# A change to a kernel

A Trainium2 kernel in raw Bass. Each change is traced through the code before it is run; then its result is given, and at the end why.

## The inputs

From the reference program:

~~~python
D_MODEL = 1024
BATCH = 1
SEQ = 256
DEPTH = 2
PLE_DIM = 256
N_EVEN = (DEPTH + 1) // 2
N_ODD = DEPTH // 2
D_FF = 2816
NORM_EPS = 1e-6
LN_EPS = 1e-5
GM_CHUNK = 128
GM_HEADS = 8
GM_HEAD_DIM = 128
GM_WIDTH = GM_HEADS * GM_HEAD_DIM
SSD_HEAD_DIM = 64
SSD_HEADS = 16
SSD_INNER = SSD_HEADS * SSD_HEAD_DIM
SSD_GROUPS = 2
SSD_STATE = 128
SSD_CONV = 4
SSD_CHUNK = 128
SSD_CONV_CH = SSD_INNER + 2 * SSD_GROUPS * SSD_STATE
HYB_IN = 2 * GM_WIDTH + SSD_INNER + SSD_CONV_CH + SSD_HEADS
HYB_OUT = GM_WIDTH + SSD_INNER
MLA_HEADS = 16
MLA_NOPE = 128
MLA_ROPE = 64
MLA_V = 128
MLA_Q_LORA = 256
MLA_KV_LORA = 128
MLA_QK = MLA_NOPE + MLA_ROPE
MLA_IN = MLA_Q_LORA + MLA_KV_LORA + MLA_ROPE
ROPE_BASE = 10000.0
ATTN_BLOCK = 128
kernel_name = "hybrid_gmlp_ssd_mla_macaron"
~~~

The reference program's inputs, by name, type and shape:

~~~text
x: float32 [1, 256, 1024]
p: float32 [2, 1, 256, 256]
positions: int32 [1, 256]
ffn1_pre_g: float32 [2, 1024]
ffn1_w_in: float32 [2, 1024, 5632]
ffn1_w_down: float32 [2, 2816, 1024]
ffn1_post_g: float32 [2, 1024]
mix_pre_g: float32 [2, 1024]
mix_post_g: float32 [2, 1024]
ffn2_pre_g: float32 [2, 1024]
ffn2_w_in: float32 [2, 1024, 5632]
ffn2_w_down: float32 [2, 2816, 1024]
ffn2_post_g: float32 [2, 1024]
ple_pre_g: float32 [2, 1024]
ple_w_gate: float32 [2, 1024, 1024]
ple_w_proj: float32 [2, 256, 1024]
ple_post_g: float32 [2, 1024]
hyb_w_in: float32 [1, 1024, 4624]
gm_ln_g: float32 [1, 1024]
gm_ln_b: float32 [1, 1024]
gm_w_s: float32 [1, 8, 128, 128]
gm_b_s: float32 [1, 8, 128]
ssd_conv_w: float32 [1, 4, 1536]
ssd_conv_b: float32 [1, 1536]
ssd_dt_bias: float32 [1, 16]
ssd_a_log: float32 [1, 16]
ssd_d: float32 [1, 16]
ssd_norm_g: float32 [1, 1024]
hyb_w_out: float32 [1, 2048, 1024]
mla_w_in: float32 [1, 1024, 448]
mla_q_norm_g: float32 [1, 256]
mla_kv_norm_g: float32 [1, 128]
mla_w_uq: float32 [1, 256, 3072]
mla_w_ukv: float32 [1, 128, 4096]
mla_w_out: float32 [1, 2048, 1024]
~~~

## The kernel

This version passes the check below. Parts that the changes do not touch are left out, as marked.

~~~python
from contextlib import ExitStack
import numpy as np
import concourse.bass as bass
from concourse import mybir
D = 1024
SEQ = 256
P = 128
D_FF = 2816
PLE = 256
BANK = 512
UNIT = 2048
RING = 5
KT = D // P
EPS = 1e-6
# ... lines 15 to 20 left out
HEADS = 16
NOPE, ROPE, VD = 128, 64, 128
Q_LORA, KV_LORA = 256, 128
# ... lines 24 to 28 left out
def hybrid_trunk(nc, stages, a, out):
# ... lines 30 to 39 left out
    with ctx:
        base = 16512
        at = [base]
        def place(name, shape, dt=f32, offset=None):
            size = int(np.prod(shape[1:])) * (2 if dt == bf16 else 4)
            if offset is None:
                offset = at[0]
                at[0] += (size + 31) // 32 * 32
            return nc.alloc_sbuf_tensor_at(name, shape, dt, offset=offset)
# ... lines 49 to 54 left out
        c_at = at[0]
# ... lines 56 to 63 left out
        ident = place("ident", [P, P])
# ... lines 65 to 68 left out
        cosT = place("cosT", [P, 2, ROPE // 2])
        sinT = place("sinT", [P, 2, ROPE // 2])
# ... lines 71 to 89 left out
        PS = ctx.enter_context(nc.psum_tensor("PS", [P, 8, BANK], f32))
        A, B, C, T = 0, 1, 2, 3
# ... lines 92 to 94 left out
        def sem(name):
            if name not in sems:
                sems[name] = ctx.enter_context(nc.semaphore(name))
            return sems[name]
# ... lines 99 to 105 left out
        def link(eng, name, ins):
            chains[name] += 1
            ins.then_inc(sem(name), 1)
            eng.wait_ge(sem(name), chains[name])
# ... lines 110 to 115 left out
        def split_hi(act, n):
# ... lines 117 to 119 left out
            act.activation(WH[:, n % RING, :], raw[:, n % RING, :], ACT.Copy).then_inc(sem("w_hi"), 1)
        def split_lo(dve, n):
# ... lines 122 to 124 left out
            dve.tensor_tensor(WL[:, n % RING, :], raw[:, n % RING, :], WH[:, n % RING, :],
                              ALU.subtract).then_inc(sem("w_lo"), 1)
        def splitter(eng, split):
            done = [0]
            def split_to(n):
                while done[0] <= n:
                    split(eng, done[0])
                    done[0] += 1
# ... lines 133 to 139 left out
        def tok(t):
            return slice(t * P, (t + 1) * P)
# ... lines 142 to 152 left out
        def wide(pe, n, t, bank, xh, xl, kt, start, stop, done=None, middle=None):
# ... lines 154 to 167 left out
        def col(s, t, what):
            c = (2 * s + t) * 8 + what
            return stat[:, c:c + 1]
        SQ, RS = 0, 1
# ... lines 172 to 183 left out
        def post_square(act, s, t):
# ... lines 185 to 187 left out
            for b in range(2):
# ... lines 189 to 194 left out
                elif stages[s][0] == "mla":
                    act.wait_ge(sem("ml_sq"), 2)
                else:
                    act.wait_ge(sem("pre_sq"), 2 * s + 2)
                act.activation(junk[:, half(b)], src, ACT.Square, scale=1.0 / 32 / post_factor(s),
                               accum_out=col(s, t, POST_SQ + b)).then_inc(sem("post_sq"), 1)
# ... lines 201 to 205 left out
        def pre_square(act, s, t):
            h_ready(act, s, t)
            if t:
                act.wait_ge(sem("pre_sq"), 2 * s + 1)
                if stages[s][0] == "mla":
                    act.wait_ge(sem("ml_sq"), 1)
# ... lines 212 to 215 left out
        def inverse_rms(pool, s, t):
            pool.wait_ge(sem("pre_sq"), 2 * s + t + 1)
            link(pool, "pool_chain", pool.tensor_scalar(col(s, t, RS), col(s, t, SQ), 1.0, EPS, ALU.mult, ALU.add))
            if stages[s][0] == "ffn":
                link(pool, "pool_chain", pool.tensor_scalar(col(s, t, POST_EPS), col(s, t, RS),
                                                            EPS / post_factor(s) ** 2, None, ALU.mult))
            pool.tensor_tensor(col(s, t, RS), col(s, t, RS), nhalf[:, 0:1], ALU.pow).then_inc(sem("pre_rs"), 1)
# ... lines 223 to 241 left out
        def update_h(dve, s, t, b):
            dve.wait_ge(sem("post_y"), 4 * s + 2 * t + b + 1)
            dve.scalar_tensor_tensor(h[:, t, half(b)], hn[:, t, half(b)], col(s, t, POST_RS), h[:, t, half(b)],
                                     ALU.mult, ALU.add).then_inc(sem("h_new"), 1)
# ... lines 246 to 285 left out
        def x_high(act, s, t, halves=(0, 1)):
            for a_ in halves:
                act.wait_ge(sem("x_tr"), 4 * s + 2 * t + a_ + 1)
                act.activation(x_half(XH, t, a_), x_psum(s, t, a_), ACT.Copy).then_inc(sem("x_hi"), 1)
# ... lines 290 to 294 left out
        def first_x_high(act, t, a_):
# ... lines 296 to 298 left out
            for q in range(4):
                kt = 4 * a_ + q
                ins = act.activation(XH[:, kt, tok(t)], PS[:, x_bank(0, t, a_), q * P:(q + 1) * P], ACT.Copy,
                                     scale=qg_cols[:, kt:kt + 1])
# ... lines 303 to 310 left out
        def load_table(act, func):
            act.activation(mark[:, 4:5], nhalf[:, 0:1], func)
# ... lines 313 to 329 left out
        def first_part_hi(act, n, part):
            act.wait_ge(sem(f"w_part{2 * n + part}"), 16)
            act.activation(unit_part(WH, n, part), unit_part(raw, n, part), ACT.Copy).then_inc(sem("w_part_hi"), 1)
# ... lines 333 to 500 left out
        def ffn_mult(dve, f, n):
            for t in range(2):
                ffn_product_done(dve, "up", f, t, n)
                dve.wait_ge(sem("silu"), 2 * f + t + 1)
                dve.tensor_tensor(act_h[:, t, :], PS[:, (C, A)[t], :], sg[:, t, :], ALU.mult).then_inc(sem("acted"), 1)
# ... lines 506 to 509 left out
        def ffn_high(act, f):
            act.wait_ge(sem("h_tr"), f + 1)
            act.activation(h_tile(HH), h_bank(), ACT.Copy).then_inc(sem("h_hi"), 1)
        def ffn_low(dve, f):
            dve.wait_ge(sem("h_hi"), f + 1)
            dve.tensor_tensor(h_tile(HL), h_bank(), h_tile(HH), ALU.subtract).then_inc(sem("h_lo"), 1)
        def rs_row_act(act, f):
            act.wait_ge(sem("rs_tr"), f + 1)
            act.activation(rs_row[:, :], PS[:, 6, 0:SEQ], ACT.Copy).then_inc(sem("rs_there"), 1)
# ... lines 519 to 536 left out
        def block_high(act, f, v):
            act.wait_ge(sem("b_act"), block_count(f, v))
            act.activation(BH[:, v % SLOTS, :], actb[:, v % 2, :], ACT.Copy).then_inc(sem("b_hi"), 1)
# ... lines 540 to 543 left out
        def ffn_act(act, s, done, split_to):
# ... lines 545 to 561 left out
            for p in range(8):
# ... lines 563 to 572 left out
                if p == 6 and s + 1 < NS and stages[s + 1][0] == "ple":
                    act.wait_ge(sem("p_loaded"), 16 * (stages[s + 1][1] + 1))
                    act.activation(p_hi[:, :, :], p_raw[:, :, :], ACT.Copy).then_inc(sem("p_hi"), 1)
# ... lines 576 to 641 left out
        def ple_sigmoid(act, s, t, b):
# ... lines 643 to 648 left out
            act.activation(gsb[:, t, half(b)], PS[:, n, :], ACT.Sigmoid, scale=col(s, t, RS)).then_inc(sem("ple_sig"), 1)
# ... lines 650 to 699 left out
        CW, CB, BS = smc(0, 48), smc(48, 12), smc(60, 8)
# ... lines 701 to 726 left out
        def hyb_pe(pe, s):
# ... lines 728 to 810 left out
            def transpose_out(src, t, done):
                for q in range(8):
                    ins = pe.transpose(PS[:, CT + q // 4, (q % 4) * P:(q % 4 + 1) * P],
                                       src[:, t, q * P:(q + 1) * P], ident[:, :])
                ins.then_inc(sem(done), 1)
            def out_unit(j, t):
                if j == 0:
                    pe.wait_ge(sem("hy_mixv"), t + 1)
                    pe.wait_ge(sem("hy_yalo"), t + 1)
                if j == 4:
                    pe.wait_ge(sem("hy_ylo"), t + 1)
                wide(pe, u + 18 + j, t, 4 + 2 * t, CH, CL, 2 * j, j == 0, j == 7, "out_done" if j == 7 else None,
                     middle=next_x(pe, s) if (j, t) == (7, 1) else None)
# ... lines 824 to 831 left out
            for kt in range(KT):
                ins = product(pe, PS[0:HEADS, P1, 0:SEQ], dt_hi[:, kt, :], dt_lo[:, kt, :], XH[:, kt, :], XL[:, kt, :],
# ... lines 834 to 837 left out
            for t in range(2):
                ins = pe.transpose(PS[:, P1, t * HEADS:(t + 1) * HEADS], dtT[:, tok(t)], ident[0:HEADS, 0:HEADS])
# ... lines 840 to 844 left out
            pe.matmul(PS[:, C, 0:32], tri[:, :], DA, start=True, stop=True)
            pe.matmul(PS[:, C, 32:48], tri[:, P - 1:P].broadcast_to([P, P]), DA[:, 0:HEADS], start=True, stop=True)\
# ... lines 847 to 855 left out
            for g in range(2):
                pe.transpose(PS[:, C, g * P:(g + 1) * P], cx[:, 8 + g, 3:3 + P], ident[:, :])
# ... lines 858 to 881 left out
            out_unit(0, 0)
            diagonal(0, 1)
            transpose_ya(1)
            out_unit(1, 0)
            out_unit(0, 1)
            cumulated(1, 0)
            out_unit(1, 1)
            cumulated(1, 1)
            out_unit(2, 0)
# ... lines 891 to 901 left out
            out_unit(2, 1)
            transpose_y(0)
            out_unit(3, 0)
            out_unit(3, 1)
            transpose_y(1)
            for j, t in lagged(range(4, 8)):
                out_unit(j, t)
        def hyb_act(act, s, done, split_to):
            u = first[s]
            def evacuate(idx):
                act.wait_ge(sem("w_used"), u + 2 * idx + 2)
                if idx in XBC:
                    if idx:
                        act.wait_ge(sem("hy_trx"), idx)
                    dst, f = xt[:, :, :], ACT.Copy
                elif idx in Z:
                    dst, f = zs[:, :, (idx - 3) * BANK:(idx - 2) * BANK], ACT.Silu
                elif idx in V:
                    dst, f = vt[:, :, (idx - 5) * BANK:(idx - 4) * BANK], ACT.Gelu_apprx_tanh
                else:
                    if idx == 8:
                        act.wait_ge(sem("hy_trx"), 3)
                    dst, f = ug[:, idx - 7, :, :], ACT.Gelu_apprx_tanh
                if idx == 0:
                    act.wait_ge(sem("pre_rs"), 2 * s + 2)
                for t in range(2):
                    ins = act.activation(dst[:, t, :], PS[:, PAIR[idx] + t, :], f, scale=col(s, t, RS))
                ins.then_inc(sem("hy_ev"), 1)
            def first_tap(j):
# ... lines 931 to 935 left out
                for q in range(4):
                    c = 4 * j + q
                    ins = act.activation(ca[:, q, :], cx[:, c, 0:SEQ], ACT.Identity, bias=CB[:, c:c + 1],
                                         scale=CW[:, 4 * c:4 * c + 1])
# ... lines 940 to 943 left out
            def decay(n):
                act.wait_ge(sem("hy_seg"), n + 1)
                act.activation(Eg[:, n % 2, :, :], Eg[:, n % 2, :, :], ACT.Exp).then_inc(sem("hy_exp"), 1)
            def copy_xs(t):
                act.wait_ge(sem("hy_back"), t + 1)
                act.activation(xs[:, t, :], flat_pair(CT), ACT.Copy).then_inc(sem("hy_xs"), 1)
            def out_high(t, base, tr, hi):
                act.wait_ge(sem(tr), t + 1)
                act.activation(CH[:, base:base + 8, tok(t)],
                               pair(CT).rearrange("p a (k n) -> p (a k) n", n=P), ACT.Copy).then_inc(sem(hi), 1)
            split_to(u + 3)
            act.wait_ge(sem("hy_dtw"), 16)
            act.activation(dt_hi[:, :, :], dt_w[:, :, :], ACT.Copy).then_inc(sem("hy_dth"), 1)
            act.wait_ge(sem("hy_small"), 32)
            act.activation(NEGA, ALOG, ACT.Exp).then_inc(sem("hy_al"), 1)
# ... lines 959 to 975 left out
            act.activation(EX, NA, ACT.Exp).then_inc(sem("hy_ex"), 1)
# ... lines 977 to 983 left out
            act.activation(DTE, DTE, ACT.Exp)
            act.activation(EA, ACS[:, HEADS:2 * HEADS], ACT.Exp).then_inc(sem("hy_dte"), 1)
# ... lines 986 to 994 left out
            act.activation(Btok[:, :], PS[:, C, 0:2 * P], ACT.Copy).then_inc(sem("hy_bt"), 1)
# ... lines 996 to 1017 left out
            act.activation(stT[:, :, :], pair(CT), ACT.Copy).then_inc(sem("hy_stv"), 1)
# ... lines 1019 to 1023 left out
        def hyb_dve(dve, s, done, split_to):
            u = first[s]
            def chain(ins):
                link(dve, "dve_chain", ins)
# ... lines 1028 to 1031 left out
            def taps(j, which):
# ... lines 1033 to 1036 left out
                for tap in which:
                    for q in range(4):
                        c = 4 * j + q
                        ins = dve.scalar_tensor_tensor(ca[:, q, :], cx[:, c, tap:tap + SEQ], CW[:, 4 * c + tap:4 * c + tap + 1],
                                                       ca[:, q, :], ALU.mult, ALU.add)
# ... lines 1042 to 1045 left out
            def segment(t, g):
# ... lines 1047 to 1052 left out
                c = t * HEADS + g * GH
                chain(dve.tensor_tensor(Eg[:, g, :, :], flat_pair(CT).rearrange("p (h l) -> p h l", h=GH),
                                        per_head(ACS[:, c:c + GH], GH, P), ALU.subtract))
                dve.tensor_scalar(Eg[:, g, :, :], Eg[:, g, :, :], 0.0, None, ALU.min).then_inc(sem("hy_seg"), 1)
            def weigh(t, g):
                n = 2 * t + g
                dve.wait_ge(sem("hy_exp"), n + 1)
                dve.tensor_tensor(Eg[:, g, :, :], Eg[:, g, :, :],
                                  cbm[:, n, :].unsqueeze(1).broadcast_to([P, GH, P]), ALU.mult)\
                   .then_inc(sem("hy_G"), 1)
            def times_dt(t):
                dve.wait_ge(sem("hy_xs"), t + 1)
                dve.tensor_tensor(heads(xd[:, t, :]), heads(flat_pair(CT)),
                                  per_head(DT[:, t * HEADS:(t + 1) * HEADS], HEADS, 64), ALU.mult)\
# ... lines 1067 to 1074 left out
            def normalise(c):
                dve.wait_ge(sem("hy_mv"), c + 1)
                dve.wait_ge(sem("hy_rv"), c + 1)
                for r in range(8):
                    v = vt[:, c, r * P:(r + 1) * P]
                    ins = dve.tensor_scalar(v, v, MV[:, 2 * r:2 * r + 1], RV[:, r:r + 1], ALU.subtract, ALU.mult)
                ins.then_inc(sem("hy_vn"), 1)
                dve.wait_ge(sem("hy_vn"), c + 1)
            def gate_v(c):
                dve.wait_ge(sem("hy_mix"), c + 1)
                b = (P1, P2)[c]
                dve.tensor_tensor(heads(vt[:, c, :], 8), heads(flat_pair(b), 8), per_head(BS, 8, P), ALU.add)\
# ... lines 1087 to 1091 left out
            def out_low(t, base, hi, lo):
                dve.wait_ge(sem(hi), t + 1)
                dve.tensor_tensor(CL[:, base:base + 8, tok(t)], pair(CT).rearrange("p a (k n) -> p (a k) n", n=P),
                                  CH[:, base:base + 8, tok(t)], ALU.subtract).then_inc(sem(lo), 1)
            def gated(t):
                dve.wait_ge(sem("hy_yd"), 2 * t + 2)
                dve.wait_ge(sem("hy_skip"), t + 1)
                dve.tensor_tensor(xs[:, t, :], flat_pair(P0), xs[:, t, :], ALU.add).then_inc(sem("hy_y"), 1)
                if t:
                    dve.wait_ge(sem("hy_y"), 3)
                    chain(dve.tensor_tensor(xs[:, t, :], xs[:, t, :], yo[:, :], ALU.add))
# ... lines 1103 to 1107 left out
            dve.tensor_tensor(dt_lo[:, :, :], dt_w[:, :, :], dt_hi[:, :, :], ALU.subtract).then_inc(sem("hy_dtl"), 1)
# ... lines 1109 to 1119 left out
            dve.tensor_copy(dtT[:, :], PS[0:HEADS, P1, 0:SEQ]).then_inc(sem("hy_dtc"), 1)
# ... lines 1121 to 1125 left out
            for t in range(2):
                hs = slice(t * HEADS, (t + 1) * HEADS)
                ins = dve.scalar_tensor_tensor(X0[:, hs], PS[:, P1, hs], col(s, t, RS), DTB, ALU.mult, ALU.add)
# ... lines 1129 to 1133 left out
            chain(dve.tensor_scalar(S1, EX, 2.0, None, ALU.add))
# ... lines 1135 to 1139 left out
            for c in terms[7:0:-1]:
                chain(dve.scalar_tensor_tensor(PO, PO, c, S2, ALU.add, ALU.mult))
            chain(dve.scalar_tensor_tensor(PO, PO, terms[0], S1, ALU.add, ALU.mult))
            chain(dve.scalar_tensor_tensor(DT, X0, 0.0, PO, ALU.max, ALU.add))
            dve.wait_ge(sem("hy_al"), 1)
            dve.scalar_tensor_tensor(DA.rearrange("p (t h) -> p t h", t=2), DT.rearrange("p (t h) -> p t h", t=2), -1.0,
                                     NEGA.unsqueeze(1).broadcast_to([P, 2, HEADS]), ALU.mult, ALU.mult)\
# ... lines 1147 to 1150 left out
            dve.tensor_copy(ACS, PS[:, C, 0:48]).then_inc(sem("hy_acv"), 1)
            dve.wait_ge(sem("hy_acv"), 1)
            dve.tensor_tensor(DTE, ACS[:, 32:48], ACS[:, 0:HEADS], ALU.subtract).then_inc(sem("hy_dea"), 1)
# ... lines 1154 to 1158 left out
            dve.tensor_tensor(heads(xde[:, :]), heads(xd[:, 0, :]), per_head(DTE, HEADS, 64), ALU.mult)
# ... lines 1160 to 1166 left out
            dve.tensor_tensor(cbm[:, :, :], PS[:, T, :].rearrange("p (n l) -> p n l", l=P),
                              tri[:, :].unsqueeze(1).broadcast_to([P, 4, P]), ALU.mult).then_inc(sem("hy_cbm"), 1)
# ... lines 1169 to 1200 left out
            dve.tensor_tensor(heads(yo[:, :]), heads(flat_pair(CT)), per_head(EA, HEADS, 64), ALU.mult)\
# ... lines 1202 to 1210 left out
        def hyb_early(pool):
# ... lines 1212 to 1216 left out
            pool.tensor_tensor(wsT[:, :, :], wsT[:, :, :], tri[:, :].unsqueeze(1).broadcast_to([P, 8, P]), ALU.mult)\
                .then_inc(sem("hy_wsm"), 1)
        def hyb_pool(pool, s):
# ... lines 1220 to 1224 left out
            for t in range(2):
                pool.wait_ge(sem("hy_xs"), t + 1)
                pool.tensor_tensor(heads(xs[:, t, :]), heads(xs[:, t, :]), per_head(DV, HEADS, 64), ALU.mult)\
                    .then_inc(sem("hy_skip"), 1)
            for c in range(2):
# ... lines 1230 to 1232 left out
                link(pool, "pool_chain", pool.tensor_scalar(RV, MV.rearrange("p (h q) -> p h q", q=2)[:, :, 1], LN_EPS, None,
                                                            ALU.add))
# ... lines 1235 to 1238 left out
                link(pool, "pool_chain", pool.tensor_tensor(vt[:, c, :], vt[:, c, :], gm_g[:, :], ALU.mult))
                pool.tensor_tensor(vt[:, c, :], vt[:, c, :], gm_b[:, :], ALU.add).then_inc(sem("hy_v"), 1)
            pool.wait_ge(sem("w_used"), first[s] + 18)
            pool.dma_start(ng[:, :], a["ssd_g"].partition_broadcast(P)).then_inc(sem("hy_ng"), 16)
            for t in range(2):
                pool.wait_ge(sem("hy_ysq"), 2 * t + 2)
                ms, rs = GQ[:, 2 * t:2 * t + 2], GQ[:, 4 + 2 * t:6 + 2 * t]
                link(pool, "pool_chain", pool.tensor_scalar(rs, ms, 1.0 / 512, EPS, ALU.mult, ALU.add))
                pool.tensor_tensor(rs, rs, nhalf[:, 0:2], ALU.pow).then_inc(sem("hy_yrs"), 1)
        HALF = ROPE // 2
        kT = place("kT", [P, HEADS, SEQ], offset=x_at)
        o = s_at
        qT = place("qT", [P, HEADS, SEQ], offset=o); o += 16384
        vv = place("vv", [P, 2, HEADS * VD], offset=o); o += 16384
        qrT = place("qrT", [P, 8, SEQ], offset=o); o += 8192
        krT = place("krT", [P, 2, SEQ], offset=o); o += 2048
# ... lines 1255 to 1260 left out
        cn = place("cn", [P, 2, BANK], offset=c_at)
        cTH = place("cTH", [P, 3, SEQ], f32r, offset=c_at + 4096)
        cTL = place("cTL", [P, 3, SEQ], f32r, offset=c_at + 4096 + 3072)
        cg = place("cg", [P, Q_LORA + KV_LORA], offset=c_at + 10240)
        ra = place("ra", [P, HEADS, HALF], offset=c_at + 12288)
# ... lines 1266 to 1284 stand in the diff
            return PS[:, lo:lo + 2, :]
        def piece_emptied(pe, n):
            for m in range(n - 1, -1, -1):
                if PIECES[m][0] == PIECES[n][0]:
# ... lines 1289 to 1291 left out
        def piece_ready(eng, s, n):
            if PIECES[n][2] is None:
                eng.wait_ge(sem("ml_X"), sum(PIECES[i][2] is None for i in range(n + 1)))
            else:
                eng.wait_ge(sem("w_used"), first[s] + PIECES[n][2] + 1)
        def piece_filled(ins, n):
            ins.then_inc(sem("ml_X" if PIECES[n][2] is None else "w_used"), 1)
        def mla_pe(pe, s):
# ... lines 1300 to 1308 stand in the diff
                split_done(pe, u + j)
                wh = whole(WH, u + j).rearrange("p (k n) -> p k n", k=4)
# ... lines 1311 to 1317 stand in the diff
                    kt = 4 * j + q
                    ins = product(pe, PS[:, 2 * t, 0:448], XH[:, kt, tok(t)], XL[:, kt, tok(t)],
                                  wh[:, q, 0:448], wl[:, q, 0:448], kt == 0, kt == KT - 1)
                if t == 1:
                    ins.then_inc(sem("w_used"), 1)
                elif j == 1:
# ... lines 1324 to 1330 stand in the diff
                for c in range(2):
                    for q in range(2):
                        ins = product(pe, PS[:, PIECES[n][0][c], :], cTH[:, q, tok(t)], cTL[:, q, tok(t)],
                                      wh[:, q, c * BANK:(c + 1) * BANK], wl[:, q, c * BANK:(c + 1) * BANK],
                                      q == 0, q == 1)
                piece_filled(ins, n)
# ... lines 1337 to 1342 stand in the diff
                    ins = product(pe, PS[:, PIECES[n][0][c], :], cTH[:, 2, tok(t)], cTL[:, 2, tok(t)],
                                  whole(WH, u + 3)[:, cols], whole(WL, u + 3)[:, cols], True, True)
                piece_filled(ins, n)
            def turned(n, unit, kts, h0, base):
                piece_emptied(pe, n)
                split_done(pe, unit)
                wh = whole(WH, unit).rearrange("p (k n) -> p k n", k=kts)
                wl = whole(WL, unit).rearrange("p (k n) -> p k n", k=kts)
                for r in range(4):
                    out_ap = PS[:, PIECES[n][0][r // 2], (r % 2) * SEQ:(r % 2 + 1) * SEQ]
                    w = slice((h0 + r) * P, (h0 + r + 1) * P)
                    for q in range(kts):
                        ins = product(pe, out_ap, wh[:, q, w], wl[:, q, w], cTH[:, base + q, :], cTL[:, base + q, :],
                                      q == 0, q == kts - 1)
                piece_filled(ins, n)
# ... lines 1358 to 1363 stand in the diff
                        ins = pe.transpose(PS[:, PIECES[n][0][r // 2], (r % 2) * SEQ + t * P:(r % 2) * SEQ + (t + 1) * P],
                                           qr[:, t, w:w + P], ident[:, :])
                piece_filled(ins, n)
            rope_queries(0)
            values(0, 0)
            transpose_latents(1)
            values(0, 1)
# ... lines 1371 to 1383 stand in the diff
                for t in range(2):
                    n = (t + 1) * P
                    dst = PS[:, hd % 2, t * P:t * P + n]
                    pe.matmul(dst, qT[:, hd, tok(t)], kT[:, hd, 0:n], start=True, stop=False)
                    ins = pe.matmul(dst, qrT[:, hd // 2, tok(t)], krT[:, hd % 2, 0:n], start=False, stop=True)
                ins.then_inc(sem("ml_S"), 1)
            def transpose_probabilities(hd):
# ... lines 1391 to 1393 left out
                for q in range(3):
                    ins = pe.transpose(PS[:, C, q * P:(q + 1) * P], pr[:, hd % 2, q * P:(q + 1) * P], ident[:, :])
                ins.then_inc(sem("ml_PT"), 1)
            def weighted_values(hd):
                pe.wait_ge(sem("ml_PTe"), hd + 1)
                if hd % 2 == 0 and hd:
                    pe.wait_ge(sem("ml_Olo"), hd // 2)
                lo = (hd % 2) * SEQ
                w = slice(hd * VD, (hd + 1) * VD)
                pe.matmul(PS[:, T, lo:lo + SEQ], vv[:, 0, w], pT[:, hd % 2, 0:SEQ], start=True, stop=False)
                ins = pe.matmul(PS[:, T, lo + P:lo + SEQ], vv[:, 1, w], pT[:, hd % 2, SEQ:3 * P], start=False, stop=True)
                ins.then_inc(sem("ml_O"), 1)
            def out_unit(j, t):
                pe.wait_ge(sem("ml_Olo"), j + 1)
                wide(pe, u + 7 + j, t, 4 + 2 * t, CH, CL, 2 * j, j == 0, j == 7, "out_done" if j == 7 else None,
                     middle=next_x(pe, s) if (j, t) == (7, 1) else None)
# ... lines 1410 to 1438 stand in the diff
        def empty(n, op):
            def four(tile, h0):
                return tile[:, h0:h0 + 4, :].rearrange("p (a h) n -> p a (h n)", a=2)
# ... lines 1442 to 1451 stand in the diff
        def mla_act(act, s, done, split_to):
            u = first[s]
            split_to(u + 3)
            def latent_squares(t):
# ... lines 1456 to 1459 left out
                act.wait_ge(sem("pre_rs"), 2 * s + t + 1)
                act.wait_ge(sem("pre_sq"), 2 * s + t + 1)
                act.activation(junk[:, 0:Q_LORA], PS[:, 2 * t, 0:Q_LORA], ACT.Square, scale=col(s, t, RS),
# ... lines 1463 to 1468 stand in the diff
                   .then_inc(sem("ml_chi"), 1)
# ... lines 1470 to 1475 stand in the diff
            pre_square(act, s, 1)
            split_to(u + 4)
            latents_high(0)
            latent_squares(1)
            split_to(u + 5)
            take(V00)
            latents_high(1)
            take(V01)
# ... lines 1484 to 1498 stand in the diff
                    p = pr[:, hd % 2, t * P:t * P + (t + 1) * P]
                    c = 2 * hd + t
                    ins = act.activation(p, p, ACT.Exp, bias=NMX[:, c:c + 1], scale=SCALE, accum_out=SUM[:, c:c + 1])
                ins.then_inc(sem("ml_exp"), 1)
            def copy_pT(hd):
                act.wait_ge(sem("ml_PT"), hd + 1)
                if hd >= 2:
                    act.wait_ge(sem("ml_O"), hd - 1)
# ... lines 1507 to 1520 stand in the diff
            split_to(u + 16)
        def mla_dve(dve, s, done, split_to):
            u = first[s]
            def rotate(x, y, t, n, tmp):
# ... lines 1525 to 1537 stand in the diff
                link(dve, "dve_chain", dve.tensor_tensor(z_, x0, sn, ALU.mult))
# ... lines 1539 to 1565 stand in the diff
                rotate(piece_view(n).rearrange("p b (n a h) -> p b n a h", a=2, h=HALF),
                       qr[:, t, :].rearrange("p (b n a h) -> p b n a h", b=2, a=2, h=HALF), t, HEADS, tmp)\
                    .then_inc(sem("ml_qr"), 1)
                dve.wait_ge(sem("ml_qr"), t + 1)
            def take(n):
                piece_ready(dve, s, n)
                empty(n, dve.tensor_copy).then_inc(sem("ml_XD"), 1)
            def maxima(hd):
# ... lines 1574 to 1576 left out
                for t in range(2):
                    c = 2 * hd + t
                    n = (t + 1) * P
                    ins = dve.tensor_tensor_reduce(out=pr[:, hd % 2, t * P:t * P + n], in0=PS[:, hd % 2, t * P:t * P + n],
                                                   in1=cmask[:, 2 * P - n:2 * P], scale=1.0, scalar=-3.0e38, op0=ALU.add,
# ... lines 1582 to 1586 left out
            def normalise(hd):
                dve.wait_ge(sem("ml_exp"), hd + 1)
                r = SUM[:, 2 * hd:2 * hd + 2]
                link(dve, "dve_chain", dve.reciprocal(r, r))
                for t in range(2):
                    p = pr[:, hd % 2, t * P:t * P + (t + 1) * P]
                    c = 2 * hd + t
# ... lines 1594 to 1626 stand in the diff
                dve.wait_ge(sem("ml_Ohi"), j + 1)
                dve.tensor_tensor(CL[:, 2 * j:2 * j + 2, :], PS[:, T, :].rearrange("p (k n) -> p k n", n=SEQ),
                                  CH[:, 2 * j:2 * j + 2, :], ALU.subtract).then_inc(sem("ml_Olo"), 1)
            split_to(u + 15)
        def mla_early(pool):
            link(pool, "pool_chain", pool.memset(cmask[:, :], 0.0))
            pool.affine_select(out=cmask[:, P:2 * P], in_=cmask[:, P:2 * P], compare_op=ALU.is_ge, fill=NEG,
                               base=0, pattern=[[-1, P]], channel_multiplier=1).then_inc(sem("ml_cm"), 1)
            pool.memset(krT[:, :, :], 0.0).then_inc(sem("ml_kz"), 1)
            pool.dma_start(cg[:, 0:Q_LORA], a["q_g"].partition_broadcast(P)).then_inc(sem("ml_cg"), 16)
# ... lines 1637 to 1651 stand in the diff
        inv = place("inv", [P, HALF], offset=r_at + 64)
        ang = place("ang", [P, 2, HALF], offset=r_at + 256)
        turns = place("turns", [P, 2, HALF], offset=r_at + 512)
        sh = place("sh", [P, 2, HALF], offset=r_at + 768)
# ... lines 1656 to 1663 left out
        def prelude_pool(pool):
            if not has_mla:
                return
            pool.dma_start(rp[:, :], a["positions"]).then_inc(sem("rope_pos"), 16)
            pool.dma_start(inv[:, :], a["inv"].partition_broadcast(P)).then_inc(sem("rope_pos"), 16)
        def prelude_act(act):
            if not has_mla:
                return
            act.wait_ge(sem("rope_arg"), 1)
            act.activation(sinT[:, :, :], ang[:, :, :], ACT.Sin)
            act.activation(sh[:, :, :], ang[:, :, :], ACT.Sin, scale=0.5).then_inc(sem("rope_sin"), 1)
        def prelude_dve(dve):
            if not has_mla:
                return
            def chain(ins):
                link(dve, "dve_chain", ins)
            dve.wait_ge(sem("rope_pos"), 32)
# ... lines 1681 to 1684 left out
            chain(dve.tensor_scalar(turns[:, :, :], ang[:, :, :], float(1 / (2 * np.pi)), MAGIC, ALU.mult, ALU.add))
            chain(dve.tensor_scalar(turns[:, :, :], turns[:, :, :], MAGIC, None, ALU.subtract))
            for part in parts:
                chain(dve.scalar_tensor_tensor(ang[:, :, :], turns[:, :, :], -part, ang[:, :, :], ALU.mult, ALU.add))
            dve.tensor_scalar(ang[:, :, :], ang[:, :, :], LIMIT, -LIMIT, ALU.min, ALU.max).then_inc(sem("rope_arg"), 1)
        def prelude_dve_end(dve):
            if not has_mla:
                return
            dve.wait_ge(sem("rope_sin"), 1)
            link(dve, "dve_chain", dve.tensor_tensor(sh[:, :, :], sh[:, :, :], sh[:, :, :], ALU.mult))
            dve.tensor_scalar(cosT[:, :, :], sh[:, :, :], -2.0, 1.0, ALU.mult, ALU.add).then_inc(sem("rope_done"), 1)
# ... lines 1696 to 1702 left out
        def _(sp):
# ... lines 1704 to 1706 left out
            sp.dma_start(h[:, 0, :], a["x"][tok(0), :]).then_inc(sem("x_loaded0"), 16)
# ... lines 1708 to 1710 left out
            sp.dma_start(h[:, 1, :], a["x"][tok(1), :]).then_inc(sem("x_loaded1"), 16)
# ... lines 1712 to 1715 left out
            for t in range(2):
                for b in range(2):
                    h_ready(sp, NS, t, b)
                    sp.dma_start(out[tok(t), half(b)], h[:, t, half(b)]).then_inc(sem("stored"), 16)
            sp.wait_ge(sem("stored"), 64)
        @block.gpsimd
        def _(pool):
            pool.memset(zeros[:, :], 0.0).then_inc(sem("zeros"), 1)
            pool.memset(ident[:, :], 0.0)
            pool.memset(tri[:, :], 1.0)
            link(pool, "pool_chain", pool.memset(nhalf[:, :], -0.5))
            pool.affine_select(out=ident[:, :], in_=ident[:, :], compare_op=ALU.not_equal, fill=1.0, base=0,
# ... lines 1728 to 1771 left out
def units_of(w, kts, cols):
    K, N = w.shape
    v = w.reshape(K // (kts * P), kts, P, N // cols, cols)
    return v.transpose(3, 0, 2, 1, 4).reshape(-1, P, kts * cols)
def ffn_units(w_in, w_down):
    gate, up = w_in[:, :D_FF], w_in[:, D_FF:]
    out, down = [], units_of(w_down, 2, D)
    for w in (gate, up):
        out.append(units_of(w[:, :CHUNK], 4, CHUNK))
    both = np.concatenate([gate[:, CHUNK:].reshape(D, -1, 1, P), up[:, CHUNK:].reshape(D, -1, 1, P)], axis=2)
    blocks = units_of(both.reshape(D, -1), KT, 2 * P)
# ... lines 1783 to 1787 left out
def hybrid_units(w_in, w_out):
# ... lines 1789 to 1791 left out
    return [units_of(c, 4, CHUNK) for c in (xbc, z, v, u)] + [units_of(w_out, 2, D)]
def mla_units(w_in, w_uq, w_ukv, w_out):
    pad = np.zeros((D, BANK - w_in.shape[1]), w_in.dtype)
    q = w_uq.reshape(Q_LORA, HEADS, NOPE + ROPE)
    kv = w_ukv.reshape(KV_LORA, HEADS, NOPE + VD)
# ... lines 1797 to 1804 stand in the diff
    conv_w = w["ssd_conv_w"][0].T.reshape(CONV_CH // P, P, 4).transpose(1, 0, 2).reshape(P, -1)
    conv_b = w["ssd_conv_b"][0].reshape(CONV_CH // P, P).T
    inv = np.float32(1.0) / np.float32(ROPE_BASE) ** (np.arange(0, ROPE, 2, dtype=np.float32) / np.float32(ROPE))
    return {
        "dt_w": dt_w.reshape(KT, P, HEADS).transpose(1, 0, 2),
# ... lines 1810 to 1817 left out
        "positions": w["positions"][0].reshape(2, P).T,
        "inv": inv,
    }
def stream_of(stages, w):
    out = []
    for kind, i in stages:
# ... lines 1824 to 1826 left out
        elif kind == "ple":
            out.append(units_of(w["ple_w_proj"][i], 2, D))
            out.append(units_of(w["ple_w_gate"][i], 2, D))
        elif kind == "hyb":
# ... lines 1831 to 1841 left out
def kernel(**inputs):
# ... lines 1843 to 1845 left out
    arrays = {
# ... lines 1847 to 1849 left out
        "pre_g0": gains_of(STAGES, w, "pre")[0].reshape(KT, P).T,
# ... lines 1851 to 1858 left out
    out = nc.dram_tensor("out", (SEQ, D), mybir.dt.float32, kind="ExternalOutput").ap()
    hybrid_trunk(nc, STAGES, aps, out)
    r = _run(nc, [arrays], core_ids=[0])
    return r.results[0]["out"].reshape(1, SEQ, D)
~~~

## The check

Each version is built for the chip and then run in the instruction-level simulator with its race detector on. The run must end, and the outputs must be finite and agree with the reference within bounds. A version can fail by a data race, a semaphore race, a deadlock, NaN or inf, wrong values, a read of memory that it has not written, or a refusal by the build. The simulator fills memory that was never written with NaN and refuses most reads of bytes that still belong to an earlier tile.

## Change 1, to the kernel above

~~~diff
--- before.py
+++ after.py
@@ -1266,19 +1266,21 @@
         rb = place("rb", [P, HEADS, HALF], offset=c_at + 14336)
         rc = place("rc", [P, HEADS, HALF], offset=c_at + 16384)
         rd = place("rd", [P, HEADS, HALF], offset=c_at + 18432)
+        krs = place("krs", [P, 2, ROPE], offset=c_at + 20480)
+        kw = place("kw", [P, 4, 2, HALF], offset=c_at + 20992)
         LSQ, LRS = msm[:, 0:4], msm[:, 4:8]
         NMX, SUM = msm[:, 8:72], msm[:, 72:136]
         MAXS = msm[:, 136:200]
         for name in ("ml_in", "ml_cm", "ml_kz", "ml_cg", "ml_sq", "ml_rs", "ml_cn", "ml_tr", "ml_chi", "ml_clo", "ml_krT", "ml_pa",
                      "ml_pv", "ml_S", "ml_mx", "ml_nm", "ml_exp", "ml_P", "ml_PT", "ml_PTe", "ml_O", "ml_Ohi", "ml_Olo",
-                     "ml_qr", "ml_qrt", "rope_pos", "rope_arg", "rope_sin", "rope_done", "ml_X", "ml_XA", "ml_XD"):
+                     "ml_qr", "ml_qrt", "ml_ms", "ml_kr", "ml_krr", "ml_krt", "rope_pos", "rope_arg", "rope_sin", "rope_done", "ml_X", "ml_XA", "ml_XD"):
             sem(name)
         PA, PB, PC, PD = (4, 5), (6, 7), (0, 1), (2, 3)
-        ROPE0, V00, V01, ROPE1, V10, V11, K0, K1, K2, K3, Q0, Q1, R0, R1, Q2, Q3 = range(16)
+        ROPE0, V00, V01, ROPE1, V10, V11, Q0, Q1, R0, K0, K1, K2, K3, Q2, R1, Q3 = range(16)
         PIECES = [(PA, "turn", None), (PB, "act", None), (PC, "act", None), (PD, "turn", 2), (PB, "act", None),
-                  (PC, "act", 3), (PA, "act", None), (PB, "dve", None), (PC, "act", None), (PD, "dve", 4),
-                  (PA, "act", None), (PB, "dve", 5), (PC, "act", None), (PD, "dve", None), (PA, "act", None),
-                  (PB, "dve", 6)]
+                  (PC, "act", 3), (PA, "act", None), (PB, "dve", 4), (PA, "act", None), (PC, "act", None),
+                  (PB, "dve", None), (PA, "act", None), (PB, "dve", 5), (PA, "act", None), (PB, "dve", None),
+                  (PB, "act", 6)]
         DONE = {"turn": "ml_qr", "act": "ml_XA", "dve": "ml_XD"}
         def piece_view(n):
             lo = PIECES[n][0][0]
@@ -1300,9 +1302,15 @@
             u = first[s]
             def transpose_latents(t):
                 pe.wait_ge(sem("ml_cn"), t + 1)
-                for q in range(4):
+                for q in range(3):
                     ins = pe.transpose(PS[:, 2 * t + 1, q * P:(q + 1) * P], cn[:, t, q * P:(q + 1) * P], ident[:, :])
                 ins.then_inc(sem("ml_tr"), 1)
+            def transpose_rotary_key():
+                pe.wait_ge(sem("ml_krr"), 1)
+                pe.wait_ge(sem("ml_qr"), 2)
+                for t in range(2):
+                    ins = pe.transpose(PS[:, C, tok(t)], cn[:, t, 384:512], ident[:, :])
+                ins.then_inc(sem("ml_krt"), 1)
             for j, t in lagged(range(2)):
                 if (j, t) == (0, 1):
                     transpose_x(pe, s, 1, (1,))
@@ -1311,7 +1319,7 @@
                 wl = whole(WL, u + j).rearrange("p (k n) -> p k n", k=4)
                 x_there(pe, s, t, j)
                 for q in range(4):
-                    if (j, t, q) == (1, 0, 3):
+                    if (j, t, q) == (1, 0, 2):
                         transpose_x(pe, s, 1, (0,))
                     if (j, t, q) == (1, 1, 3):
                         transpose_latents(0)
@@ -1324,7 +1332,9 @@
                     ins.then_inc(sem("ml_in"), 1)
             def rope_queries(t):
                 n = (ROPE0, ROPE1)[t]
-                pe.wait_ge(sem("ml_krT"), t + 1)
+                pe.wait_ge(sem("ml_clo"), t + 1)
+                if t:
+                    pe.wait_ge(sem("ml_kr"), 2)
                 split_done(pe, u + 2)
                 wh = whole(WH, u + 2).rearrange("p (k n) -> p k n", k=2)
                 wl = whole(WL, u + 2).rearrange("p (k n) -> p k n", k=2)
@@ -1337,6 +1347,8 @@
             def values(t, part):
                 n = ((V00, V01), (V10, V11))[t][part]
                 piece_emptied(pe, n)
+                if n == V01:
+                    pe.wait_ge(sem("ml_kr"), 1)
                 split_done(pe, u + 3)
                 for c in range(2):
                     cols = slice((2 * part + c) * BANK, (2 * part + c + 1) * BANK)
@@ -1358,6 +1370,7 @@
             def transpose_ropes(part):
                 n = (R0, R1)[part]
                 piece_emptied(pe, n)
+                pe.wait_ge(sem("ml_qr"), 2)
                 for r in range(4):
                     for t in range(2):
                         w = (4 * part + r) * P
@@ -1371,13 +1384,16 @@
             rope_queries(1)
             values(1, 0)
             values(1, 1)
-            for i in range(4):
-                turned(K0 + i, u + 4, 1, 4 * i, 2)
-            turned(Q0, u + 5, 2, 0, 0)
-            turned(Q1, u + 5, 2, 4, 0)
+            def keys(i):
+                turned((K0, K1, K2, K3)[i], u + 5, 1, 4 * i, 2)
+            def queries(i):
+                turned((Q0, Q1, Q2, Q3)[i], u + 4 if i < 2 else u + 6, 2, 4 * (i % 2), 0)
+            queries(0)
+            queries(1)
+            transpose_rotary_key()
             transpose_ropes(0)
-            transpose_ropes(1)
-            turned(Q2, u + 6, 2, 0, 0)
+            keys(0)
+            keys(1)
             def scores(hd):
                 if hd >= 2:
                     pe.wait_ge(sem("ml_mx"), hd - 1)
@@ -1410,29 +1426,39 @@
             def wait_emptied(upto):
                 pe.wait_ge(sem("ml_XA"), sum(who == "act" for _, who, _ in PIECES[:upto + 1]))
                 pe.wait_ge(sem("ml_XD"), sum(who == "dve" for _, who, _ in PIECES[:upto + 1]))
-            wait_emptied(R0)
+            wait_emptied(K0)
+            pe.wait_ge(sem("ml_krT"), 1)
             scores(0)
             scores(1)
-            turned(Q3, u + 6, 2, 4, 0)
-            wait_emptied(R1)
+            keys(2)
             for j in range(8):
                 if j == 1:
+                    wait_emptied(Q2)
+                if j == 2:
                     wait_emptied(Q3)
                 transpose_probabilities(2 * j)
                 if j < 7:
                     scores(2 * j + 2)
-                if j:
+                if j == 0:
+                    keys(3)
+                if j == 1:
+                    transpose_ropes(1)
+                if 0 < j < 7:
                     out_unit(j - 1, 0)
+                if j == 7:
+                    out_unit(5, 1)
                 transpose_probabilities(2 * j + 1)
                 if j < 7:
                     scores(2 * j + 3)
                 weighted_values(2 * j)
-                if j == 7:
-                    weighted_values(2 * j + 1)
-                if j > 1:
+                if j == 0:
+                    queries(2)
+                if j == 1:
+                    queries(3)
+                if 1 < j < 7:
                     out_unit(j - 2, 1)
-                if j < 7:
-                    weighted_values(2 * j + 1)
+                weighted_values(2 * j + 1)
+            out_unit(6, 0)
             out_unit(7, 0)
             out_unit(6, 1)
             out_unit(7, 1)
@@ -1442,10 +1468,10 @@
             if n in (V00, V01, V10, V11):
                 t, part = n // V10, n % 2 == (0 if n < V10 else 1)
                 dst = vv[:, t, part * 1024:(part + 1) * 1024].rearrange("p (a n) -> p a n", a=2)
-            elif n < Q0:
+            elif n in (K0, K1, K2, K3):
                 dst = four(kT, 4 * (n - K0))
             elif n in (R0, R1):
-                dst = four(qrT, 4 * (n - R0))
+                dst = four(qrT, 4 * (R0, R1).index(n))
             else:
                 dst = four(qT, 4 * (Q0, Q1, Q2, Q3).index(n))
             return op(dst, piece_view(n))
@@ -1463,6 +1489,8 @@
                                accum_out=LSQ[:, t:t + 1])
                 act.activation(junk[:, Q_LORA:Q_LORA + KV_LORA], PS[:, 2 * t, Q_LORA:Q_LORA + KV_LORA], ACT.Square,
                                scale=col(s, t, RS), accum_out=LSQ[:, 2 + t:3 + t]).then_inc(sem("ml_sq"), 1)
+                act.activation(krs[:, t, :], PS[:, 2 * t, 384:448], ACT.Copy, scale=col(s, t, RS))\
+                   .then_inc(sem("ml_kr"), 1)
             def latents_high(t):
                 act.wait_ge(sem("ml_tr"), t + 1)
                 act.activation(cTH[:, :, tok(t)], PS[:, 2 * t + 1, 0:384].rearrange("p (k n) -> p k n", n=P), ACT.Copy)\
@@ -1470,6 +1498,11 @@
             def take(n):
                 piece_ready(act, s, n)
                 empty(n, lambda dst, src: act.activation(dst, src, ACT.Copy)).then_inc(sem("ml_XA"), 1)
+            def rotary_key():
+                act.wait_ge(sem("ml_krt"), 1)
+                act.wait_ge(sem("ml_kz"), 1)
+                act.activation(krT[0:ROPE, 0, :], PS[0:ROPE, C, 0:SEQ], ACT.Copy)
+                act.activation(krT[ROPE:P, 1, :], PS[ROPE:P, C, 0:SEQ], ACT.Copy).then_inc(sem("ml_krT"), 1)
             x_high(act, s, 1, (0,))
             latent_squares(0)
             x_high(act, s, 1, (1,))
@@ -1484,15 +1517,13 @@
             split_to(u + 6)
             take(V10)
             take(V11)
+            take(Q0)
+            split_to(u + 7)
+            rotary_key()
+            take(R0)
             take(K0)
-            split_to(u + 7)
-            take(K2)
+            load_table(act, ACT.Exp)
             split_to(u + 8)
-            take(Q0)
-            take(R0)
-            take(Q2)
-            load_table(act, ACT.Exp)
-            split_to(u + 9)
             def exponentials(hd):
                 act.wait_ge(sem("ml_nm"), hd + 1)
                 for t in range(2):
@@ -1507,14 +1538,17 @@
                 act.activation(pT[:, hd % 2, :], PS[:, C, 0:3 * P], ACT.Copy).then_inc(sem("ml_PTe"), 1)
             exponentials(0)
             exponentials(1)
+            take(K2)
             for j in range(8):
                 copy_pT(2 * j)
                 if j < 7:
                     exponentials(2 * j + 2)
-                split_to(max(u + 8 + j, u + 10))
+                split_to(u + 8 + j)
                 copy_pT(2 * j + 1)
                 if j < 7:
                     exponentials(2 * j + 3)
+                if j < 2:
+                    take((Q2, Q3)[j])
                 act.wait_ge(sem("ml_O"), 2 * j + 2)
                 act.activation(CH[:, 2 * j:2 * j + 2, :], PS[:, T, :].rearrange("p (k n) -> p k n", n=SEQ), ACT.Copy)\
                    .then_inc(sem("ml_Ohi"), 1)
@@ -1525,13 +1559,10 @@
                 c = cosT[:, t, :].unsqueeze(1).broadcast_to([P, n, HALF])
                 sn = sinT[:, t, :].unsqueeze(1).broadcast_to([P, n, HALF])
                 w, x_, y_, z_ = (m[:, 0:n, :] for m in tmp)
-                if n == 1:
-                    x0, x1, y0, y1 = x[:, :, 0, :], x[:, :, 1, :], y[:, :, 0, :], y[:, :, 1, :]
-                else:
-                    def two(v):
-                        return v.rearrange("p (b n) h -> p b n h", b=2)
-                    c, sn, w, x_, y_, z_ = (two(v) for v in (c, sn, w, x_, y_, z_))
-                    x0, x1, y0, y1 = x[:, :, :, 0, :], x[:, :, :, 1, :], y[:, :, :, 0, :], y[:, :, :, 1, :]
+                def two(v):
+                    return v.rearrange("p (b n) h -> p b n h", b=2)
+                c, sn, w, x_, y_, z_ = (two(v) for v in (c, sn, w, x_, y_, z_))
+                x0, x1, y0, y1 = x[:, :, :, 0, :], x[:, :, :, 1, :], y[:, :, :, 0, :], y[:, :, :, 1, :]
                 dve.tensor_tensor(w, x0, c, ALU.mult)
                 dve.tensor_tensor(x_, x1, sn, ALU.mult)
                 dve.tensor_tensor(y_, x1, c, ALU.mult)
@@ -1539,27 +1570,22 @@
                 dve.tensor_tensor(y0, w, x_, ALU.subtract)
                 return dve.tensor_tensor(y1, y_, z_, ALU.add)
             tmp = (ra, rb, rc, rd)
+            def latent_means(t):
+                dve.wait_ge(sem("ml_sq"), t + 1)
+                dve.tensor_scalar(LRS[:, t:t + 1], LSQ[:, t:t + 1], 1.0 / Q_LORA, EPS, ALU.mult, ALU.add)
+                dve.tensor_scalar(LRS[:, 2 + t:3 + t], LSQ[:, 2 + t:3 + t], 1.0 / KV_LORA, EPS, ALU.mult, ALU.add)\
+                   .then_inc(sem("ml_ms"), 1)
             def latents(t):
                 dve.wait_ge(sem("ml_rs"), t + 1)
+                dve.wait_ge(sem("ml_kr"), t + 1)
                 q, kv = slice(0, Q_LORA), slice(Q_LORA, Q_LORA + KV_LORA)
                 dve.scalar_tensor_tensor(cn[:, t, q], PS[:, 2 * t, q], LRS[:, t:t + 1], cg[:, q], ALU.mult, ALU.mult)
-                dve.scalar_tensor_tensor(cn[:, t, kv], PS[:, 2 * t, kv], LRS[:, 2 + t:3 + t], cg[:, kv], ALU.mult, ALU.mult)
-                kr = ra[:, 2 + 2 * t:4 + 2 * t, :]
-                link(dve, "dve_chain", rotate(PS[:, 2 * t, 384:448].rearrange("p (n a h) -> p n a h", n=1, a=2),
-                                              kr.unsqueeze(1), t, 1, tmp))
-                for twice in range(2):
-                    lo = 384 + 64 * twice
-                    ins = dve.tensor_scalar(cn[:, t, lo:lo + 64], kr.rearrange("p a h -> p (a h)"), col(s, t, RS), None,
-                                            ALU.mult)
-                ins.then_inc(sem("ml_cn"), 1)
+                dve.scalar_tensor_tensor(cn[:, t, kv], PS[:, 2 * t, kv], LRS[:, 2 + t:3 + t], cg[:, kv], ALU.mult, ALU.mult)\
+                   .then_inc(sem("ml_cn"), 1)
             def latents_low(t):
                 dve.wait_ge(sem("ml_chi"), t + 1)
                 dve.tensor_tensor(cTL[:, :, tok(t)], PS[:, 2 * t + 1, 0:384].rearrange("p (k n) -> p k n", n=P),
-                                  cTH[:, :, tok(t)], ALU.subtract)
-                if t == 0:
-                    dve.wait_ge(sem("ml_kz"), 1)
-                dve.tensor_copy(krT[0:ROPE, 0, tok(t)], PS[0:ROPE, 2 * t + 1, 384:512])
-                dve.tensor_copy(krT[ROPE:P, 1, tok(t)], PS[ROPE:P, 2 * t + 1, 384:512]).then_inc(sem("ml_krT"), 1)
+                                  cTH[:, :, tok(t)], ALU.subtract).then_inc(sem("ml_clo"), 1)
             def turn(t):
                 n = (ROPE0, ROPE1)[t]
                 piece_ready(dve, s, n)
@@ -1594,33 +1620,34 @@
                     ins = dve.tensor_scalar(p, p, SUM[:, c:c + 1], None, ALU.mult)
                 ins.then_inc(sem("ml_P"), 1)
             split_to(u + 2)
+            latent_means(0)
             dve.wait_ge(sem("ml_cg"), 32)
             latents(0)
             latents_low(0)
-            split_to(u + 4)
+            split_to(u + 3)
+            latent_means(1)
             latents(1)
-            split_to(u + 5)
             latents_low(1)
             turn(0)
+            split_to(u + 4)
             turn(1)
+            split_to(u + 5)
+            take(Q1)
             split_to(u + 6)
             take(K1)
-            take(K3)
             split_to(u + 7)
-            take(Q1)
-            split_to(u + 8)
-            take(R1)
             dve.wait_ge(sem("ml_cm"), 1)
             maxima(0)
             maxima(1)
             normalise(0)
             normalise(1)
-            take(Q3)
             for j in range(8):
                 if j < 7:
                     maxima(2 * j + 2)
                     normalise(2 * j + 2)
-                split_to(max(u + 8 + j, min(u + 9 + j, u + 10)))
+                if j < 2:
+                    take((K3, R1)[j])
+                split_to(u + 7 + j)
                 if j < 7:
                     maxima(2 * j + 3)
                     normalise(2 * j + 3)
@@ -1637,15 +1664,24 @@
             pool.dma_start(cg[:, Q_LORA:Q_LORA + KV_LORA], a["kv_g"].partition_broadcast(P)).then_inc(sem("ml_cg"), 16)
         def mla_pool(pool, s):
             for t in range(2):
-                pool.wait_ge(sem("ml_sq"), t + 1)
-                pool.tensor_scalar(LRS[:, t:t + 1], LSQ[:, t:t + 1], 1.0 / Q_LORA, EPS, ALU.mult, ALU.add)
-                link(pool, "pool_chain", pool.tensor_scalar(LRS[:, 2 + t:3 + t], LSQ[:, 2 + t:3 + t], 1.0 / KV_LORA, EPS,
-                                                            ALU.mult, ALU.add))
+                pool.wait_ge(sem("ml_ms"), t + 1)
                 both = LRS[:, t:t + 3:2]
                 link(pool, "pool_chain", pool.tensor_tensor(both, both, nhalf[:, 0:2], ALU.pow))
                 pool.tensor_scalar(both, both, col(s, t, RS), None, ALU.mult).then_inc(sem("ml_rs"), 1)
                 if t == 0:
                     inverse_rms(pool, s, 1)
+            pool.wait_ge(sem("ml_kr"), 2)
+            pool.wait_ge(sem("ml_cn"), 2)
+            x0, x1 = krs[:, :, 0:HALF], krs[:, :, HALF:ROPE]
+            pool.tensor_tensor(kw[:, 0, :, :], x0, cosT[:, :, :], ALU.mult)
+            pool.tensor_tensor(kw[:, 1, :, :], x1, sinT[:, :, :], ALU.mult)
+            pool.tensor_tensor(kw[:, 2, :, :], x1, cosT[:, :, :], ALU.mult)
+            link(pool, "pool_chain", pool.tensor_tensor(kw[:, 3, :, :], x0, sinT[:, :, :], ALU.mult))
+            for twice in range(2):
+                lo = 384 + ROPE * twice
+                pool.tensor_tensor(cn[:, :, lo:lo + HALF], kw[:, 0, :, :], kw[:, 1, :, :], ALU.subtract)
+                ins = pool.tensor_tensor(cn[:, :, lo + HALF:lo + ROPE], kw[:, 2, :, :], kw[:, 3, :, :], ALU.add)
+            ins.then_inc(sem("ml_krr"), 1)
         r_at = s_at + 16384
         rp = place("rp", [P, 2], i32, offset=r_at)
         rf = place("rf", [P, 2], offset=r_at + 32)
@@ -1797,8 +1833,9 @@
     return [units_of(np.concatenate([w_in, pad], axis=1), 4, BANK),
             units_of(q[:, :, NOPE:].reshape(Q_LORA, HEADS * ROPE), 2, D),
             units_of(kv[:, :, NOPE:].reshape(KV_LORA, HEADS * VD), 1, UNIT),
+            units_of(q[:, :, :NOPE].reshape(Q_LORA, HEADS * NOPE), 2, D)[0:1],
             units_of(kv[:, :, :NOPE].reshape(KV_LORA, HEADS * NOPE), 1, UNIT),
-            units_of(q[:, :, :NOPE].reshape(Q_LORA, HEADS * NOPE), 2, D),
+            units_of(q[:, :, :NOPE].reshape(Q_LORA, HEADS * NOPE), 2, D)[1:2],
             units_of(w_out, 2, D)]
 def mixer_arrays(w):
     dt_w = w["hyb_w_in"][0][:, 2 * GM_W + SSD_IN + CONV_CH:]
~~~

### Trace

1. The hunks in order.
   - `krs` goes at c_at+20480 (512 B) and `kw` at c_at+20992 (1024 B). Semaphores `ml_ms`, `ml_kr`, `ml_krr`, `ml_krt` are added, and PIECES is reordered.
   - PE transposes three latent blocks instead of four, gains `transpose_rotary_key` into bank 2, and moves `transpose_x(.., (0,))` from q 3 to q 2.
   - `rope_queries` waits on `ml_clo` and `ml_kr`, V01 on `ml_kr`, and `transpose_ropes` on `ml_qr`.
   - Units become u+4 for queries 0-1, u+5 for keys and u+6 for queries 2-3. K2, K3, Q2, R1 and Q3 move around or into the head loop.
   - `empty` selects by name. ACT copies `krs` and evacuates `krT`.
   - DVE computes the means and drops the key rotation. Pool rotates the key.
   - The unit list in `mla_units` follows.

2. Does the PIECES order match every queue? The indices are Q0=6, Q1=7, R0=8, K0=9, K1=10, K2=11, K3=12, Q2=13, R1=14, Q3=15. PE issues Q0, Q1, R0, K0, K1, K2, then K3 and Q2 in j=0, and R1 and Q3 in j=1: ascending. ACT takes 1, 2, 4, 5, 6, 8, 9, 11, 13, 15, and DVE takes 7, 10, 12, 14. Both match their owners, so the counts in `ml_X`, `ml_XA` and `ml_XD` mean the intended pieces.

3. Weight units. The `w_used` entries 2, 3, 4, 5, 6 sit on ROPE1, V11, Q1, K3 and Q3. `queries(i)` uses u+4 or u+6 and `keys` uses u+5. `mla_units` emits query half `[0:1]`, keys, query half `[1:2]`. One half holds 1024 columns, 8 heads, hence `4 * (i % 2)`. Agreed.

4. PSUM banks. R0 follows Q0 in (4,5), K2 follows R0, and Q2 follows K2. K1 follows Q1 in (6,7), then K3, R1, Q3. Each goes through `piece_emptied`. Scores use banks 0 and 1: `wait_emptied(K0)` asks XA 7, XD 1, so K0 has left (0,1). `out_unit(0, 0)` uses the pair from bank 4 at j=1, after `wait_emptied(Q2)` (XA 9, XD 3). `out_unit(0, 1)` uses the pair from bank 6 at j=2, after `wait_emptied(Q3)` (XA 10, XD 4).

5. Are the heads present when scored? scores(0..3) need Q0, K0, R0 and `krT`: waited. scores(4) at j=1 needs Q1, K1: XD 3 covers them. scores(8) at j=3 needs Q2, K2, R1, and scores(12) needs Q3, K3: all emptied by the wait at j=2.

6. Could the loop lock? At j=0 PE runs tp(0), scores(2), K3, tp(1), scores(3), wv(0), Q2, wv(1).
   - DVE takes K3 after normalise(2). That needs scores(2) and exponentials(2), neither dependent on K3's emptying.
   - ACT took K2 before the loop, so Q2 may be written. ACT takes Q2 after exponentials(3) and before `act.wait_ge(sem("ml_O"), 2)`.
   - At j=1 PE runs tp(2), scores(4), R1, out_unit(0,0), tp(3), scores(5), wv(2), Q3, wv(3). DVE takes R1 after normalise(4), and Q3 waits for it. ACT takes Q3 before its `ml_O` wait of 4. No cycle.

7. The ring of five. ACT `split_to(u+8+j)` reuses the slot of u+3+j. u+8 needs V11, u+9 needs Q1, u+10 (j=2) needs K3 from j=0, u+11 (j=3) needs Q3 from j=1, u+12 (j=4) needs out_unit(0,1) from j=2, and u+15 (j=7) needs out_unit(3,1) from j=5. DVE reaches u+7+j at trip j. PE needs u+6+j for `out_unit(j - 1, 0)`, supplied a trip earlier; `out_unit(7, .)` needs u+14, reached at j=7. The final `split_to` calls stay.

8. Output units. Column t=0 gets 0..5 in j=1..6, then 6 and 7. Column t=1 gets 0..4 in j=2..6, 5 at j=7, then 6 and 7. Every unit occurs once and in order.

9. Before the loop.
   - DVE `latent_means(0)` waits `ml_sq` 1 and raises `ml_ms`. Pool finishes `ml_rs`, then `inverse_rms(pool, s, 1)` waits for ACT's `pre_square`, which precedes `latents_high(0)`.
   - PE's values(0,0) needs u+3, split by DVE before `latent_means(1)`. transpose_latents(1) needs `ml_cn` 2, hence `ml_sq` 2 and `ml_kr` 2, both from latent_squares(1).
   - queries(0) needs u+4, split after turn(0), whose piece PE has already filled. This chain ends too.

10. Removed waits. The old `ml_krT` wait in `rope_queries` also covered the low latents; `ml_clo` now rides on that subtraction. ACT's new read of bank 2t is ordered before DVE by `dve.wait_ge(sem("ml_kr"), t + 1)`, before V01 in banks 0 and 1 by `ml_kr` 1, and before ROPE1 in 2 and 3 by `ml_kr` 2.

11. The rotary key. `krs` is [P,2,64]; x0, x1, `cosT`, `sinT` and the `kw[:, i]` views are all [P,2,32], in SBUF, legal for Pool. The link on the fourth product waits for Pool's last write. The Trainium skill's GPSIMD page says consecutive Pool instructions are no barrier between cores, each serving its own 16 partitions. Here every lane reads only its own partition, and a core finishes its earlier shares before its share of the linked one. Columns 384..511 of `cn` are all written. Does Pool see the tables finished? `ml_cn` 2 comes from DVE, the writer of `cosT`, which waited for `rope_sin` before that write. The call site of the prelude's end is left out.

12. `transpose_rotary_key` writes columns 0..255 of bank 2 after `ml_qr` 2 emptied ROPE1. Both 64-row halves hold the key, so ACT's copies to `krT[0:ROPE, 0]` and `krT[ROPE:P, 1]` stay in their partitions and follow `ml_kz`. PE waits `ml_krT` 1 before scores, hence before tp(0) overwrites bank 2. The scale RS is applied once, in `krs`, and rotation is linear.

13. Do late turned pieces read `cTH`/`cTL` (c_at+4096..10240) after `CH` overwrote them? The placements of `CH` and `CL` are left out. If `CH` began at c_at, j=0 and j=1 would write bytes 0..4096, holding only finished `cn`. j=2 reaches 4096 after `ml_O` 6, behind Q3 on PE, whose matmuls complete in order by the skill's TensorE page. A `CL` at +16384 would reach 20480 at j=2, long after Pool's rotation. What else occupies c_at+20480..22016 is not printed.

14. The earlier `transpose_x` depends on x for t=1, not on the remaining product of (1,0); its body is left out. `empty` maps V pieces as before: index 4 gives t 1 part 0, index 5 part 1. R1 maps to index 1 of `(R0, R1)`, giving qrT 4..7.

15. No printed line yields a fault. The riskiest new access is ACT's scaled copy of the rotary key from bank 2t, closed by DVE's `ml_kr` wait and PE's two `ml_kr` waits. Next is reading `cTH` inside the loop, supported by Q3 ending before trip 2. The remaining risk is in unseen placements. The forecast is a pass.

Verdict before the run: it passes the check (chance of passing: 80 in 100).

### Result

The version passed the check. It also gave the right result on a Trainium2 chip.

## Why change 1 passed

A near version failed with a data race:

~~~text
PsumBankConflict: PSUM bank conflict (core 0): DVE READ(PS) and the earlier Activation READ(PS) both use PSUM bank 2, partitions 0-31, and nothing orders them: the earlier instruction is Activation instruction #397 and engine DVE is only synchronized with Activation instructions through #396.
Prior Instruction I-1545 : ACT Activation out=[dt.float32@krs_123_set+64:[[128, 128], [1, 64]]] in=[dt.float32@PS_set+1408:[[4096, 128], [1, 64]], 0, dt.float32@stat_61_set+89:[[128, 128], [1, 1]], 0] func=ActivationFunctionType.Copy  update:S[ml_kr]++1
[cut]
~~~

From that version to this one:

~~~diff
--- before.py
+++ after.py
@@ -1578,4 +1578,5 @@
             def latents(t):
                 dve.wait_ge(sem("ml_rs"), t + 1)
+                dve.wait_ge(sem("ml_kr"), t + 1)
                 q, kv = slice(0, Q_LORA), slice(Q_LORA, Q_LORA + KV_LORA)
                 dve.scalar_tensor_tensor(cn[:, t, q], PS[:, 2 * t, q], LRS[:, t:t + 1], cg[:, q], ALU.mult, ALU.mult)
~~~

The riskiest addition is the ACT copy into `krs`, which reads `PS[:, 2 * t, 384:448]` while DVE's `latents(t)` is about to read the same bank. ACT issues the two squares, the second raising `ml_sq`, and then the copy raising `ml_kr`. DVE's `ml_rs` wait reaches back through Pool, `ml_ms` and `ml_sq`, so it covers the squares but not the copy behind them. `dve.wait_ge(sem("ml_kr"), t + 1)` covers it.

The near version lacks exactly that line. Its message names bank 2, so t = 1, with DVE synchronized through Activation instruction #396 while the `krs` copy is #397. Both accesses are reads. The Trainium skill's PSUM page says that two engines on one bank and quadrant collide even as reads, whichever columns they touch, so columns 384 to 447 against 0 to 383 give no protection. The rule thus comes from both the message and that page.

PE's later writes are held back too: V01 waits for `ml_kr` 1 and ROPE1 for `ml_kr` 2. The old kernel had no `krs` copy; DVE rotated the key out of PSUM itself, so the `ml_sq` chain was enough there.

The trace in hindsight. Step 10 decided it, pairing the new ACT read with DVE's `ml_kr` wait, and step 15 ranked that access as the riskiest. The recounts hold: XA 7 and XD 1 at K0, 9 and 3 at Q2, 10 and 4 at Q3.

Step 11 left the prelude's call site open, step 13 assumed positions for `CH` and `CL`, and step 14 left the body of `transpose_x` unseen. The simulator pass settles that none of these breaks the check, though it does not show the actual offsets. The chip result is separate evidence that the output is right there.

To carry over. When a new PSUM read is added on one engine behind the instruction whose semaphore releases another engine to the same bank and quadrant, check that the other engine is also ordered after the new read, for example by a wait for its own increment, even when both only read.
